# A change to a kernel

A Trainium2 kernel in raw Bass. Each change is traced through the code before it is run; then its result is given, and at the end why.

## The inputs

From the reference program:

~~~python
D_MODEL = 2048
BATCH = 1
SEQ = 256
DEPTH = 1
CHUNK = 64
Q_BLOCK = 128
HEAD_DIM = 128
SB_HEADS = 8
DN_HEADS = 8
SB_WIDTH = SB_HEADS * HEAD_DIM
DN_WIDTH = DN_HEADS * HEAD_DIM
MIX_WIDTH = SB_WIDTH + DN_WIDTH
SHORT_CONV = 4
FFN_CONV = 3
D_FF = 5632
IN_COLS = 3 * SB_WIDTH + 4 * DN_WIDTH + 2 * DN_HEADS
EPS = 1e-6
kernel_name = "sb_gdn_hybrid_convffn_block"
_drawn_inputs = setup_inputs
def setup_inputs(seed: int = 0) -> dict:
    key = jax.random.key(seed)
    ks = jax.random.split(key, 20)
    f32 = jnp.float32
    nrm = lambda k, shape, s: jax.random.normal(k, shape, f32) * s
    gain = lambda k, shape: 1.0 + 0.05 * jax.random.normal(k, shape, f32)
    dt = jnp.exp(jax.random.uniform(ks[5], (DEPTH, DN_HEADS), f32, math.log(1e-3), math.log(1e-1)))
    return {
        "x": jax.random.normal(ks[0], (BATCH, SEQ, D_MODEL), f32),
        "w_in": nrm(ks[1], (DEPTH, D_MODEL, IN_COLS), D_MODEL ** -0.5),
        "sb_out_gain": gain(ks[2], (DEPTH, HEAD_DIM)),
        "dn_conv_w": nrm(ks[3], (DEPTH, SHORT_CONV, 3 * DN_WIDTH), SHORT_CONV ** -0.5),
        "dn_a_log": jnp.log(jax.random.uniform(ks[4], (DEPTH, DN_HEADS), f32, 1.0, 16.0)),
        "dn_dt_bias": dt + jnp.log(-jnp.expm1(-dt)),
        "dn_out_gain": gain(ks[6], (DEPTH, HEAD_DIM)),
        "w_out": nrm(ks[7], (DEPTH, MIX_WIDTH, D_MODEL), MIX_WIDTH ** -0.5),
        "ln_mix_pre": gain(ks[8], (DEPTH, D_MODEL)),
        "ln_mix_post": gain(ks[9], (DEPTH, D_MODEL)),
        "w_up": nrm(ks[10], (DEPTH, D_MODEL, 2 * D_FF), D_MODEL ** -0.5),
        "ffn_conv_w": nrm(ks[11], (DEPTH, FFN_CONV, 2 * D_FF), FFN_CONV ** -0.5),
        "ffn_conv_b": nrm(ks[12], (DEPTH, 2 * D_FF), 0.01),
        "w_down": nrm(ks[13], (DEPTH, D_FF, D_MODEL), D_FF ** -0.5),
        "ln_ffn_pre": gain(ks[14], (DEPTH, D_MODEL)),
        "ln_ffn_post": gain(ks[15], (DEPTH, D_MODEL)),
    }
def setup_inputs(seed=0):
    import zlib
    import numpy as np
    out = dict(_drawn_inputs(seed))
    spreads = {}
    factors = {'dn_out_gain': 2.669, 'ffn_conv_b': 7.09}
    for name, (base, spread) in spreads.items():
        noise = np.random.default_rng([zlib.crc32(name.encode()), seed]).standard_normal(out[name].shape)
        drawn = base * np.exp(spread * noise) if base else spread * noise
        out[name] = __import__('jax').numpy.asarray(drawn.astype(out[name].dtype))
    for name, factor in factors.items():
        out[name] = (out[name] * factor).astype(out[name].dtype)
    return out
~~~

## The kernel

This version passes the check below. Parts that the changes do not touch are left out, as marked.

~~~python
from contextlib import ExitStack
import numpy as np
import concourse.bass as bass
from concourse import mybir
P = 128
T = 256
D = 2048
KT = D // P
DFF = 5632
FT = DFF // P
HEADS = 8
NJ = T // P
# ... lines 13 to 25 left out
FEAT_GROUPS = 10
IN_GROUPS = 14
OUT_GROUPS = 4
SKIPPED = 4 * (IN_GROUPS - FEAT_GROUPS + OUT_GROUPS)
UP_STEPS = FT // GROUP
IN_CHUNKS = IN_GROUPS * 4
OUT_CHUNKS = OUT_GROUPS * 4
UP_CHUNKS = UP_STEPS * 8
NB = D // 512
# ... lines 35 to 50 left out
PLACE = {"ba": 10, "stat": 15, "ba_turn": 17, "scale": 16, "gate": 20, "gcum": 25, "grow": 28}
for _b, _l in enumerate((37, 104)):
    for _g in range(2):
        PLACE["kt", _b, _g] = _l + _g
        PLACE["kk", _b, _g] = _l + 2 + _g
        PLACE["low", _b, _g] = _l + 4 + _g
        PLACE["qk", _b, _g] = _l + 13 + _g
        PLACE["qa", _b, _g] = _l + 14 + _g
        PLACE["qt", _b, _g] = _l + 17 + _g
        PLACE["vt", _b, _g] = _l + 23 + _g
        PLACE["spread", _b, _g] = _l + 32 + _g
    PLACE["store", _b] = _l + 6
    PLACE["k_root", _b] = _l + 22
# ... lines 64 to 71 stand in the diff
PLACE["dexp", 0], PLACE["dexp", 1] = 40, 96
PLACE["osq"] = 111
SB_PLACE = 174
for _r, (_s, _c, _a, _o) in enumerate(((174, 10, 19, 24), (200, 9, 14, 19))):
    for _i in range(BH):
        PLACE["z", BH * _r + _i] = _s + _i // 2
        PLACE["sp", BH * _r + _i] = _s + 2 + _i
        PLACE["c", BH * _r + _i] = _s + _c + _i // 2
        PLACE["av", BH * _r + _i] = _s + _a + _i // 2
        PLACE["ot", BH * _r + _i] = _s + _o + _i // 2
# ... lines 82 to 85 left out
def hybrid_block_kernel(nc, x, x_tok, wts, w_ba, pre_gains, post_gains, head_gains, dn_conv, dn_gate, ffn_cw, ffn_cb,
# ... lines 87 to 92 left out
    with ctx:
# ... lines 94 to 99 left out
        ones = sb("ones", [P, P])
        gains = sb("gains", [P, 2, KT])
        ssq = sb("ssq", [P, 2, NJ, NB])
        stat = sb("stat", [P, 4, NJ])
# ... lines 104 to 108 left out
        mark = sb("mark", [P, 4])
# ... lines 110 to 112 left out
        xfeat = sb("xfeat", [P, KT, T])
        res = xfeat[:, :, :].rearrange("p k t -> p (k t)").rearrange("p (j d) -> p j d", j=NJ)
# ... lines 115 to 119 left out
        xhl = nc.alloc_sbuf_tensor_at("xhl", [P, KT, 2, T], f32r, offset=base)
        down = nc.alloc_sbuf_tensor_at("down", [P, NJ, D], f32, offset=base)
        down_gain = nc.alloc_sbuf_tensor_at("down_gain", [P, D], f32, offset=base + NJ * D * 4)
        down_sq = nc.alloc_sbuf_tensor_at("down_sq", [P, 4, 512], f32, offset=base + (NJ + 1) * D * 4)
        base += KT * 2 * T * 4
# ... lines 125 to 127 left out
        mix = nc.alloc_sbuf_tensor_at("mix_hl", [P, KT, 2, T], f32r, offset=base)
# ... lines 129 to 171 left out
        wba = arena[:, 48 * T:48 * T + KT * 16].rearrange("p (k n) -> p k n", n=16)
        wba_hl = nc.alloc_sbuf_tensor_at("wba_hl", [P, KT, 2, 16], f32r, offset=base + 4 * 49 * T)
# ... lines 174 to 198 left out
        def s(name):
            if name not in T_:
                T_[name] = sem(name)
            return T_[name]
# ... lines 203 to 234 left out
        def _(sp):
            for q in range(NX):
                sp.dma_start(xfeat[:, 4 * q:4 * q + 4, :], x[:, 4 * q:4 * q + 4, :]).then_inc(s(f"x_in{q}"), 16)
                if q == 0:
                    sp.dma_start(raw[:, 0, 0:PIECE], wts[0, :, 0:PIECE]).then_inc(s("first_w"), 16)
                    sp.dma_start(raw[:, 0, PIECE:CHUNK], wts[0, :, PIECE:CHUNK]).then_inc(raw_full[0], 16)
                    continue
                sp.dma_start(raw[:, q, :], wts[q, :, :]).then_inc(raw_full[q], 16)
            sp.dma_start(xcopy, x_tok).then_inc(s("x_copy_in"), 16)
            at = [NX]
            def follow(place):
                while at[0] < min((place + 8) // 4 + RAW - 1, IN_CHUNKS):
                    c = at[0]
                    at[0] += 1
                    sp.wait_ge(lo_ready, 4 * (c + 1 - RAW))
                    sp.dma_start(raw[:, c % RAW, :], wts[c, :, :]).then_inc(raw_full[c % RAW], 16)
            follow(24)
            sp.wait_ge(s("xn_lo"), KT)
            sp.dma_start(res, x_tok).then_inc(s("x_tok_in"), 16)
            follow(PLACE["grow"])
            sp.wait_ge(s("grow_sb"), 1)
            sp.dma_start(gate_rows, grow).then_inc(s("gate_rows_in"), 16)
            sp.wait_ge(s("gate_rows_in"), 16)
            sp.dma_start(dm.rearrange("p h t -> p (h t)"),
                         gate_rows.rearrange("(a n) t -> a (n t)", a=1).to_broadcast([P, HEADS * T])
                         ).then_inc(s("dm_in"), 16)
            for b in range(BATCHES):
                follow(PLACE["store", b] + 1)
                sp.wait_ge(s("low_ready"), 2 * b + 2)
                for i in range(NBLK):
                    rows_ = slice(i * BASE, (i + 1) * BASE)
                    sp.dma_start(scratch[b].rearrange("p (u i) -> p u i", i=BASE)[rows_], ltri[rows_, 0:BH, rows_]
                                 ).then_inc(s("scratch_in"), 16)
                follow(PLACE["store", b] + 5)
                sp.wait_ge(s("scratch_in"), 16 * NBLK * (b + 1))
                for jh in range(2):
                    rows_ = slice(jh * BASE // 2, (jh + 1) * BASE // 2)
                    sp.dma_start(block_l[:, rows_].rearrange("p j u i -> p (j u i)"),
                                 scratch[b].rearrange("(n j) (o x) -> n o j x", j=BASE, o=1)[:, :, rows_, :].rearrange(
                                     "n o j x -> n o (j x)").to_broadcast([NBLK, BASE, BASE * BH * BASE // 2])
                                 ).then_inc(s(f"block_in{jh}"), 16)
            follow(16 * IN_GROUPS)
            with sp.Fori(IN_CHUNKS // RAW, CHUNKS // RAW) as i:
                for slot in range(RAW):
                    sp.wait_ge(lo_ready, i * (4 * RAW) + 4 * (slot + 1 - RAW))
                    sp.dma_start(raw[:, slot, :], wts[bass.ds(i * RAW + slot, 1), :, :].rearrange("a p n -> p (a n)")
# ... lines 281 to 290 stand in the diff
        @block.gpsimd
        def _(pool):
            n = [0]
            def step(ins):
                n[0] += 1
                ins.then_inc(s("pool_step"), 1)
                pool.wait_ge(s("pool_step"), n[0])
            pool.memset(ones[:, :], 1.0).then_inc(s("const_ready"), 1)
# ... lines 299 to 311 left out
            for lv in range(LEVELS):
                w = BASE << lv
                na = P // (2 * w)
                for side in range(2):
                    m = half_columns(checker[:, lv, :], lv, side)
                    first = 0 if side else w
                    step(pool.affine_select(out=m, in_=m, compare_op=ALU.is_ge, fill=0.0, base=-first,
                                            pattern=[[-2 * w, na], [0, w]], channel_multiplier=1))
                    last = pool.affine_select(out=m, in_=m, compare_op=ALU.is_ge, fill=0.0, base=first + w - 1,
# ... lines 321 to 325 left out
            def follow(place):
                while at[0] < place:
                    at[0] += 1
                    g, j = divmod(at[0] - 13, 16)
                    if j < GROUP and 0 <= g < FEAT_GROUPS:
                        n_ = 4 * g + j
                        pool.wait_ge(bank_free, n_ + 5)
                        if n_ == 0:
                            pool.wait_ge(s("x_scale"), 1)
                        tile = proj[:, GROUP_TILE[g] + j, :]
                        query = 1 if 32 <= GROUP_TILE[g] < 40 else 0
                        pool.tensor_tensor(tile, tile, token_scale[:, query, :], ALU.mult).then_inc(s("scaled"), 1)
# ... lines 338 to 389 left out
            UG = (IN_CHUNKS + OUT_CHUNKS) // 4
            def up_scale(g):
                for q in range(GROUP):
                    pool.wait_ge(bank_free, g * 4 + (q + 5 - SKIPPED))
# ... lines 394 to 401 left out
                                       ALU.subtract).then_inc(s("act_lo"), 1)
            up_scale(UG)
            with pool.Fori(0, UP_STEPS - 1) as i:
                up_scale(i * 2 + (UG + 1))
                act_lo(i)
# ... lines 407 to 415 stand in the diff
                slot, quarter = (i // 4) % RAW, i % 4
                if isinstance(g, int) and g == 0 and i == 0:
                    act_e.wait_ge(s("first_w"), 16)
                elif quarter == 0 or isinstance(g, int) and g == 0 and i == 1:
                    act_e.wait_ge(raw_full[slot], (g + i // 16) * 16 + 16)
                act_e.wait_ge(piece_used, g * 16 + (i + 1))
                nc.scalar.activation(w_hi[:, i % RING, :], raw[:, slot, quarter * PIECE:(quarter + 1) * PIECE], ACT.Copy
                                     ).then_inc(hi_ready, 1)
            def halves(n, j, b, used):
                act_e.wait_ge(piece_used, used)
                act_e.wait_ge(bank_free, n + 1)
                nc.scalar.activation(halfs[j % 4], ps[b][:, T:2 * T], ACT.Copy).then_inc(half_ready, 1)
            def group_halves(g, j, skipped):
                halves(g * 4 + (j - skipped), j, j, g * 16 + (RING + 12 + j + 1))
            def slots(g, a, b):
                for r in range(a, b):
                    if r < 16:
                        split(g, AHEAD + r)
                    if r >= 13:
                        group_halves(g, r - 13, SKIPPED)
            act_e.dma_start(gains[:, :, :], pre_gains).then_inc(s("gains_in"), 16)
            def token_evac(g):
                n_ = g - FEAT_GROUPS
                for j in range(NJ):
# ... lines 440 to 443 left out
                    dst, func = (vtok, ACT.Copy) if n_ < 2 else (ztok, ACT.Silu)
                    nc.scalar.activation(dst[:, j, 512 * (n_ % 2):512 * (n_ % 2) + 512], ps[token_banks(g)[j]][:, :], func,
                                         scale=stat[:, 3, j:j + 1]).then_inc(s("tok_evac"), 1)
            at = [-1]
            def follow(place):
                while at[0] < place:
                    at[0] += 1
                    p = at[0]
                    g, r = divmod(p, 16)
                    if p < 16 * IN_GROUPS:
                        split(g, AHEAD + r)
                    if (p - 13) % 16 < GROUP and 13 <= p < 16 * FEAT_GROUPS + 1:
                        group_halves((p - 13) // 16, (p - 13) % 16, 0)
                    if 1 <= g <= CONV_GROUPS:
                        if r + 1 in CONV_AT[g - 1]:
                            conv_first(g - 1, CONV_AT[g - 1].index(r + 1))
                    if p in SILU_PLACE:
                        c = SILU_PLACE.index(p)
                        t0 = GROUP_TILE[c]
                        act_e.wait_ge(s("conv_done"), 4 * c + 4)
                        nc.scalar.activation(proj[:, t0:t0 + 4, :], conv[:, :, :], ACT.Silu).then_inc(s("silu_done"), 1)
                    if r == 0 and g > FEAT_GROUPS:
                        token_evac(g - 1)
            def conv_first(c, j):
# ... lines 468 to 473 left out
                nc.scalar.activation(conv[:, j, :], proj[:, t, :], ACT.Copy, scale=dcw[:, 3, t:t + 1]
                                     ).then_inc(s("conv_first"), 1)
            def input_hi(q, part=range(4)):
                act_e.wait_ge(s(f"x_in{q}"), 16)
                for k in (4 * q + kk for kk in part):
                    nc.scalar.activation(xhl[:, k, 0, :], xfeat[:, k, :], ACT.Copy, scale=gains[:, 0, k:k + 1]
                                         ).then_inc(s("xn_hi"), 1)
            act_e.wait_ge(s("const_ready"), 1)
            nc.scalar.activation(mark[:, 2:3], ones[:, 0:1], ACT.Copy)
            act_e.wait_ge(s("gains_in"), 16)
            input_hi(0, range(2))
            split(0, 0)
            input_hi(0, range(2, 4))
            for i in range(1, 4):
                split(0, i)
            act_e.dma_start(wba[:, :, :], w_ba).then_inc(s("wba_in"), 16)
            act_e.dma_start(dcw[:, :, :], dn_conv).then_inc(s("small_in"), 16)
            act_e.dma_start(gate[:, 0:2, :], dn_gate).then_inc(s("gate_in"), 16)
            act_e.dma_start(hgains[:, :, :], head_gains).then_inc(s("small_in"), 16)
            input_hi(1)
# ... lines 494 to 507 stand in the diff
                    act_e.wait_ge(s("x_sq"), j)
                follow(7 + 2 * j)
                nc.scalar.activation(xsq, xcopy[:, j, :], ACT.Square, accum_out=stat[:, 3, j:j + 1]).then_inc(s("x_sq"), 1)
            follow(11)
            act_e.wait_ge(s("row_inv"), 1)
            nc.scalar.activation(stat[:, 3, :], stat[:, 3, :], ACT.Sqrt).then_inc(s("row_root"), 1)
# ... lines 514 to 522 left out
            nc.scalar.activation(col[:, BETA, :], col[:, B_RAW, :], ACT.Exp, scale=-1.0).then_inc(s("gate_act"), 1)
            step(nc.scalar.activation(col[:, E_A, :], col[:, A_RAW, :], ACT.Abs))
            step(nc.scalar.activation(col[:, E_A, :], col[:, E_A, :], ACT.Exp, scale=-1.0))
# ... lines 526 to 530 left out
            def decay(b):
# ... lines 532 to 535 left out
                nc.scalar.activation(dm1[b], dm1[b], ACT.Exp, scale=-1.0).then_inc(s("dexp"), 1)
# ... lines 537 to 541 left out
            for b in range(BATCHES):
                h0 = BH * b
                for g in range(2):
# ... lines 545 to 549 left out
                    for r in range(0, 4, 2):
                        u = 4 * g + r
                        nc.scalar.activation(kd[:, u // 2, :], ps[4 + g][:, r * P:(r + 1) * P], ACT.Copy,
                                             scale=c_(KE, 8 * b + u))
# ... lines 554 to 574 left out
                nc.scalar.activation(col[:, KN, block_n(b)], col[:, KN, block_n(b)], ACT.Sqrt).then_inc(s("k_root"), 1)
                for g in range(2):
# ... lines 577 to 580 left out
                    for r in range(4):
                        u = 4 * g + r
                        h, j = h0 + u // 2, u % 2
                        ins = nc.scalar.activation(proj[:, 16 + h, j * P:(j + 1) * P], ps[6 + g][:, r * P:(r + 1) * P],
                                                   ACT.Copy, scale=c_(KC if j else KN, 8 * b + u))
                    ins.then_inc(s("vt_sb"), 1)
                def scaled_columns(dst, bank, name, j, done):
                    for i in range(BH):
                        cs = slice(i * P, (i + 1) * P)
                        ins = nc.scalar.activation(dst(i), bank[:, cs], ACT.Copy, scale=c_(name, 8 * b + 2 * i + j))
# ... lines 591 to 596 left out
                nc.scalar.activation(state, ps[5][:, :], ACT.Copy).then_inc(s("s_sb"), 1)
# ... lines 598 to 600 left out
                nc.scalar.activation(halves_of[:, :, 0, :], ps[4].rearrange("p (i n) -> p i n", n=P), ACT.Copy
# ... lines 602 to 609 left out
                nc.scalar.activation(v_new[1], ps[5][:, :], ACT.Copy).then_inc(s("v1_sb"), 1)
# ... lines 611 to 616 left out
            nc.scalar.activation(col[:, RS, :], col[:, RS, :], ACT.Sqrt).then_inc(s("o_root"), 1)
            def sb_exp(h):
# ... lines 619 to 622 left out
                nc.scalar.activation(SP[h % BH], SP[h % BH], ACT.Exp, scale=-1.0).then_inc(s("sb_e"), 1)
# ... lines 624 to 637 left out
            def sb_hi(h):
                follow(PLACE["ot", h] + 1)
                act_e.wait_ge(s("ot_mm"), h + 1)
                nc.scalar.activation(mix[:, 4 + h, 0, :], ZB[h % BH][:, T:2 * T], ACT.Copy).then_inc(s("sb_hi"), 1)
            def z_hi(b, g):
                act_e.wait_ge(s("zturn_mm"), 2 * b + g + 1)
                slot = (12 if b else 0) + 2 * g
                nc.scalar.activation(mix[:, slot:slot + 2, 0, :],
                                     ps[2 * b + g].rearrange("p (i t) -> p i t", t=T), ACT.Copy).then_inc(s("z_hi"), 1)
            for r in range(BATCHES):
                heads = range(BH * r, BH * r + BH)
                for h in heads:
                    follow(PLACE["sp", h] - 1)
# ... lines 651 to 662 left out
                nc.scalar.activation(col[:, SO, block_n(r)], col[:, SO, block_n(r)], ACT.Sqrt).then_inc(s("so_root"), 1)
# ... lines 664 to 670 left out
            follow(16 * IN_GROUPS)
            UG = IN_GROUPS + OUT_GROUPS
            def out_squares(c, tokens):
                for j in tokens:
                    if j == 0:
                        act_e.wait_ge(s("tok_mm"), IN_GROUPS - FEAT_GROUPS + c + 1)
                    else:
                        act_e.wait_ge(piece_used, RING + 16 * (IN_GROUPS + c + 1))
                    nc.scalar.activation(out_sq[:, 2 * c + j, :], ps[2 * c + j][:, :], ACT.Square, accum_out=ssq[:, 0, j, c:c + 1]
                                         ).then_inc(s("m_sq"), 1)
            def mixer_root(j):
                act_e.wait_ge(s("m_part"), 1)
                act_e.wait_ge(s("m_sq"), NJ * (NB - 1) + j + 1)
                nc.scalar.activation(stat[:, 0, j:j + 1], ssq[:, 0, j, NB - 1:NB], ACT.Sqrt, scale=1.0 / D,
                                     bias=part_sum[:, 0, j:j + 1]).then_inc(s("row_root"), 1)
            def first_hi(j):
                for i in range(2):
                    act_e.wait_ge(s("ht_mm" if j else "first_mm"), i + 1)
                    for kk in range(2):
                        k = 2 * i + kk
                        nc.scalar.activation(xhl[:, k, 0, j * P:(j + 1) * P],
                                             ps[4 + i][:, (2 * kk + j) * P:(2 * kk + j + 1) * P], ACT.Copy,
                                             scale=gains[:, 1, k:k + 1]).then_inc(s("hn_hi" if j else "first_hi"), 1)
            for c in range(NB):
                for r in range(16):
# ... lines 696 to 698 left out
                    if c < NB - 1 or r < 15:
                        split(IN_GROUPS + c, AHEAD + r)
# ... lines 701 to 706 left out
                    if c == NB - 1 and r == 4:
                        nc.scalar.activation(mark[:, 3:4], ones[:, 0:1], ACT.Sqrt)
            out_squares(NB - 1, (1,))
            mixer_root(1)
            split(UG, AHEAD - 1)
            first_hi(1)
            split(UG, AHEAD)
            def hidden_hi(c):
                for i in range(2):
                    act_e.wait_ge(s("ht_mm"), 2 * c + i + 1)
                    for kk in range(2):
                        k = 4 * c + 2 * i + kk
                        nc.scalar.activation(xhl[:, k, 0, :], ps[4 + 2 * (c % 2) + i][:, kk * T:(kk + 1) * T], ACT.Copy,
                                             scale=gains[:, 1, k:k + 1]).then_inc(s("hn_hi"), 1)
            slots(UG, 1, 2)
            hidden_hi(1)
            slots(UG, 2, 5)
            hidden_hi(2)
            slots(UG, 5, 8)
            hidden_hi(3)
            slots(UG, 8, 9)
            act_e.wait_ge(s("h_ready"), NJ * NB)
            act_e.wait_ge(s("m_sq"), NJ * NB)
            for j in range(NJ):
                nc.scalar.activation(hsq[:, j, :], res[:, j, :], ACT.Square, accum_out=stat[:, 1, j:j + 1]).then_inc(s("h_sq"), 1)
            slots(UG, 9, 13)
            act_e.wait_ge(s("row_inv"), 2)
            nc.scalar.activation(stat[:, 1, :], stat[:, 1, :], ACT.Sqrt).then_inc(s("row_root"), 1)
            slots(UG, 13, 17)
            UC = IN_CHUNKS + OUT_CHUNKS
# ... lines 737 to 741 left out
            def act_hi(i, q):
                act_e.wait_ge(s("prod_ready"), i * 4 + (q + 5))
                nc.scalar.activation(act[:, bass.ds(i * 4 + q, 1), 0, :].rearrange("p a t -> p (a t)"),
                                     prod[:, q % 2, :], ACT.Copy).then_inc(s("act_hi"), 1)
# ... lines 746 to 757 left out
            with act_e.Fori(0, UP_STEPS - 1) as i:
                gate_slots(i, i * 2 + (UG + 1))
                with_work(i * 2 + (UG + 2), lambda q: act_hi(i, q))
            gate_slots(UP_STEPS - 1, UG + 2 * UP_STEPS - 1)
# ... lines 762 to 764 left out
            def down_squares(c, tokens):
                for j in tokens:
                    if j == 0:
                        act_e.wait_ge(s("tok_mm"), IN_GROUPS - FEAT_GROUPS + OUT_GROUPS + c + 1)
# ... lines 769 to 782 left out
            nc.scalar.activation(stat[:, 0, :], stat[:, 1, :], ACT.Sqrt)
            for n_ in range(AHEAD + 15, NB * FT):
                down_split(n_)
                c, r = divmod(n_ - AHEAD - 2, FT)
                if c and r == 0:
                    down_squares(c - 1, range(NJ))
            for j in range(NJ):
                down_squares(NB - 1, (j,))
                act_e.wait_ge(s("f_part"), 1)
# ... lines 792 to 801 stand in the diff
            n = [0]
            def step(ins):
                n[0] += 1
                ins.then_inc(s("dve_step"), 1)
                dve.wait_ge(s("dve_step"), n[0])
            def split(g, i):
# ... lines 808 to 811 left out
            def added(n_, j, b, out_):
                dve.wait_ge(half_ready, n_ + 1)
                return V.tensor_tensor(out_, ps[b][:, 0:T], halfs[j % 4], ALU.add).then_inc(bank_free, 1)
            V.memset(mark[:, 0:1], 0.0).then_inc(bank_free, 4)
            V.memset(mark[:, 1:2], 0.0).then_inc(piece_used, RING)
            at = [-1]
            def conv_tile(c, j):
# ... lines 819 to 821 left out
                for lag in range(1, 4):
                    if lag > 1:
                        dve.wait_ge(s("conv_step"), 2 * n_ + lag - 1)
                    V.scalar_tensor_tensor(conv[:, j, lag:T], proj[:, t, 0:T - lag], dcw[:, 3 - lag, t:t + 1],
                                           conv[:, j, lag:T], ALU.mult, ALU.add
                                           ).then_inc(s("conv_done") if lag == 3 else s("conv_step"), 1)
            def follow(place):
                while at[0] < place:
                    at[0] += 1
                    p = at[0]
                    g, r = divmod(p, 16)
                    if p < 16 * IN_GROUPS:
                        split(g, AHEAD + r)
                    if (p - 13) % 16 < GROUP and 13 <= p < 16 * FEAT_GROUPS + 1:
                        g_, j = divmod(p - 13, 16)
                        added(4 * g_ + j, j, j, proj[:, GROUP_TILE[g_] + j, :])
                    if 1 <= g <= CONV_GROUPS and r in CONV_AT[g - 1]:
                        conv_tile(g - 1, CONV_AT[g - 1].index(r))
            def input_lo(q, part=range(4)):
                for k in (4 * q + kk for kk in part):
                    dve.wait_ge(s("xn_hi"), k + 1)
                    V.scalar_tensor_tensor(xhl[:, k, 1, :], xfeat[:, k, :], gains[:, 0, k:k + 1],
                                           xhl[:, k, 0, :].bitcast(f32), ALU.mult, ALU.subtract).then_inc(s("xn_lo"), 1)
            input_lo(0, range(2))
            split(0, 0)
            input_lo(0, range(2, 4))
            for i in range(1, 4):
                split(0, i)
            input_lo(1)
# ... lines 851 to 858 stand in the diff
                            ).then_inc(s("wba_lo"), 1)
            dve.wait_ge(s("const_ready"), 2)
            step(V.tensor_reduce(block_row, ident[:, :].rearrange("p (b i) -> p i b", i=BASE),
                                 mybir.AxisListType.X, ALU.add))
            follow(10)
            dve.wait_ge(s("x_sq"), NJ)
            step(V.tensor_scalar(stat[:, 3, :], stat[:, 3, :], 1.0 / D, EPS, ALU.mult, ALU.add))
            V.reciprocal(stat[:, 3, :], stat[:, 3, :]).then_inc(s("row_inv"), 1)
            follow(12)
            dve.wait_ge(s("row_root"), 1)
            for j in range(NJ):
                V.tensor_scalar(xdiag[:, j, :], ident[:, :], stat[:, 3, j:j + 1], None, ALU.mult).then_inc(s("x_diag"), 1)
# ... lines 871 to 873 left out
            V.tensor_tensor(ba_both[0:16, :], ba_both[0:16, :], ps[5][0:16, T:2 * T], ALU.add).then_inc(s("ba_sum"), 1)
            follow(PLACE["scale"])
# ... lines 876 to 883 left out
            for j in range(NJ):
                step(V.tensor_scalar(part[:, :, j], ps[6][:, 64 * j + 16:64 * j + 32], stat[:, 3, j:j + 1], None, ALU.mult))
            for j in range(NJ):
                step(V.scalar_tensor_tensor(logit[:, :, j], ps[6][:, 64 * j:64 * j + 16], stat[:, 3, j:j + 1],
                                            part[:, :, j], ALU.mult, ALU.add))
# ... lines 889 to 892 left out
            V.tensor_tensor(by_head(A_RAW), by_head(A_RAW), per_head(gate[:, 1, :]), ALU.add).then_inc(s("ba_sb"), 1)
            follow(PLACE["gate"])
            dve.wait_ge(s("gate_act"), 2)
            step(V.tensor_scalar(col[:, BETA, :], col[:, BETA, :], 1.0, None, ALU.add))
            step(V.reciprocal(col[:, BETA, :], col[:, BETA, :]))
            dve.wait_ge(s("gate_act"), 3)
            step(V.scalar_tensor_tensor(col[:, GATE, :], col[:, A_RAW, :], 0.0, col[:, LN_A, :], ALU.max, ALU.add))
# ... lines 900 to 916 left out
            for b in range(BATCHES):
# ... lines 918 to 921 left out
                step(V.tensor_reduce(col[:, KK, bn], qa[:, :, :], mybir.AxisListType.X, ALU.add))
                step(V.tensor_scalar(col[:, KN, bn], col[:, KK, bn], EPS, None, ALU.add))
# ... lines 924 to 926 left out
                for g in range(2):
# ... lines 928 to 939 left out
                    V.tensor_tensor(v, v, ltri[:, BH + 2 * g:BH + 2 * g + 2, :], ALU.add).then_inc(s("low_ready"), 1)
# ... lines 941 to 949 left out
                for i in range(1, BASE):
# ... lines 951 to 963 left out
                    V.tensor_reduce(base_cols[:, :, i:i + 1].rearrange("p u o -> p (u o)"), terms[:, :, 0:i + 1],
                                    mybir.AxisListType.X, ALU.add).then_inc(s("base_row"), 1)
# ... lines 966 to 978 left out
                for lv in range(LEVELS):
# ... lines 980 to 987 left out
                    V.tensor_tensor(v0, v0, half_columns(y, lv, 0), ALU.add)
                    ins = V.tensor_tensor(v1, v1, half_columns(y, lv, 1), ALU.add)
# ... lines 990 to 993 left out
                    else:
                        for to, up in ((turned[:, BH:UNITS, :], 1), (turned[:, 0:BH, :], 0)):
                            if lv == LEVELS - 1 and not up:
                                continue
# ... lines 998 to 1010 left out
                for i in range(BH):
                    v = proj[:, 16 + h0 + i, P:T]
                    ins = V.scalar_tensor_tensor(v, ps[6][:, i * P:(i + 1) * P], c_(NEG_CEG, 8 * b + 2 * i + 1), v,
                                                 ALU.mult, ALU.add)
# ... lines 1015 to 1019 left out
                V.tensor_tensor(v, v, ps[6].rearrange("p (i n) -> p i n", n=P), ALU.add).then_inc(s("o1_sb"), 1)
# ... lines 1021 to 1039 left out
            def z_lo(b, g):
                dve.wait_ge(s("z_hi"), 2 * b + g + 1)
                slot = (12 if b else 0) + 2 * g
                V.tensor_tensor(mix[:, slot:slot + 2, 1, :], ps[2 * b + g].rearrange("p (i t) -> p i t", t=T),
                                mix[:, slot:slot + 2, 0, :].bitcast(f32), ALU.subtract).then_inc(s("z_lo"), 1)
# ... lines 1045 to 1073 left out
            UG = IN_GROUPS + OUT_GROUPS
# ... lines 1075 to 1082 left out
            def residual(src, row, j, a_, b_, ready):
                v, r_ = src[:, j, a_:b_], res[:, j, a_:b_]
                V.scalar_tensor_tensor(r_, v, stat[:, row, j:j + 1], r_, ALU.mult, ALU.add).then_inc(s(ready), 1)
            def hidden(j, c):
                residual(mixo, 0, j, c * 512, (c + 1) * 512, "h_ready")
            def partial_sum(a, squares_, done):
                dve.wait_ge(s(squares_), NJ * (NB - 1))
                step(V.tensor_reduce(part_sum[:, a, :], ssq[:, a, :, 0:NB - 1], mybir.AxisListType.X, ALU.add))
                V.tensor_scalar(part_sum[:, a, :], part_sum[:, a, :], 1.0 / D, EPS, ALU.mult, ALU.add).then_inc(s(done), 1)
            def mixer_stat(j):
                dve.wait_ge(s("row_root"), j + 2)
                step(V.reciprocal(stat[:, 0, j:j + 1], stat[:, 0, j:j + 1]))
            def first_lo(j):
                for i in range(2):
                    dve.wait_ge(s("hn_hi" if j else "first_hi"), 2 * i + 2)
                    for kk in range(2):
                        k, t = 2 * i + kk, slice(j * P, (j + 1) * P)
                        V.scalar_tensor_tensor(xhl[:, k, 1, t], ps[4 + i][:, (2 * kk + j) * P:(2 * kk + j + 1) * P],
                                               gains[:, 1, k:k + 1], xhl[:, k, 0, t].bitcast(f32), ALU.mult, ALU.subtract
                                               ).then_inc(s("hn_lo" if j else "first_lo"), 1)
            def hidden_lo(c):
                for i in range(2):
                    dve.wait_ge(s("hn_hi"), 4 * c + 2 * i + 2)
                    for kk in range(2):
                        k = 4 * c + 2 * i + kk
                        V.scalar_tensor_tensor(xhl[:, k, 1, :], ps[4 + 2 * (c % 2) + i][:, kk * T:(kk + 1) * T],
                                               gains[:, 1, k:k + 1], xhl[:, k, 0, :].bitcast(f32), ALU.mult, ALU.subtract
                                               ).then_inc(s("hn_lo"), 1)
            dve.wait_ge(s("out_gain_in"), 16)
            dve.wait_ge(s("z_mm"), HEADS)
            for c in range(NB):
                for r in range(16 if c < NB - 1 else 17 - AHEAD):
# ... lines 1115 to 1120 left out
                    split(IN_GROUPS + c, AHEAD + r)
                    if c == 0 and r == 3:
                        z_mix(1)
                    if c == 0 and r in (7, 8):
                        z_lo(1, r - 7)
# ... lines 1126 to 1128 left out
            split(UG, 1)
            first_lo(0)
            split(UG, 2)
            split(UG, 3)
# ... lines 1133 to 1138 left out
            split(UG, 4)
            hidden(0, 2)
            split(UG, 5)
            hidden_lo(1)
            hidden(1, 2)
            split(UG, 6)
            dve.wait_ge(s("m_evac"), NJ * NB)
            hidden(0, 3)
            split(UG, 7)
            hidden_lo(2)
            hidden(1, 3)
            for r in range(8, 12):
                split(UG, r)
            hidden_lo(3)
            split(UG, 12)
            for r in range(7, 12):
                split(UG, AHEAD + r)
            dve.wait_ge(s("h_sq"), NJ)
            inverse(stat[:, 1, :])
            split(UG, AHEAD + 12)
            dve.wait_ge(s("row_root"), 4)
            for j in range(NJ):
                V.tensor_scalar(diag[:, j, :], ident[:, :], stat[:, 1, j:j + 1], None, ALU.mult).then_inc(s("h_diag"), 1)
            dve.wait_ge(s("fhist_ready"), 1)
            for q in range(GROUP):
                if q:
                    split(UG, AHEAD + 12 + q)
                added(UG * 4 + q - SKIPPED, q, q, fhist[:, q, 2:2 + T])
            dve.wait_ge(s("h_sum"), 1)
            V.tensor_copy(token_scale[:, 0, :], ps[4][:, 0:T]).then_inc(s("h_scale"), 1)
            UC = IN_CHUNKS + OUT_CHUNKS
            dve.wait_ge(s("ffn_in"), 32)
            def ffn_conv(i, part, q):
# ... lines 1172 to 1178 left out
                for k in range(3):
                    src = fhist[:, q, k:k + T]
                    if k == 0:
                        ins = V.tensor_scalar(fconv[:, b, :], src, fcw[:, 0, col], fcb[:, col], ALU.mult, ALU.add)
                    else:
                        dve.wait_ge(s("fconv_step"), i * 24 + (12 * part + 3 * q + k))
                        ins = V.scalar_tensor_tensor(fconv[:, b, :], src, fcw[:, k, col], fconv[:, b, :],
                                                     ALU.mult, ALU.add)
# ... lines 1187 to 1194 left out
            def up_group(g, work, steps):
# ... lines 1196 to 1200 left out
                if steps is not None:
                    dve.wait_ge(s("fconv_step"), steps)
                for q in range(GROUP):
                    if q:
                        split(g, AHEAD + 12 + q)
                    added(g * 4 + (q - SKIPPED), q, q, fhist[:, q, 2:2 + T])
            V.memset(mark[:, 0:1], 0.0).then_inc(s("gelu_done"), 2)
            V.memset(mark[:, 1:2], 0.0).then_inc(s("prod_ready"), 4)
            V.memset(mark[:, 2:3], 0.0).then_inc(s("act_lo"), 2)
# ... lines 1210 to 1218 left out
            def down_tile(c, j):
                dve.wait_ge(s("f_sq"), NJ * c + j + 1)
                cols_ = slice(c * 512, (c + 1) * 512)
                V.tensor_tensor(down[:, j, cols_], ps[down_bank(c, j)][:, :], down_gain[:, cols_], ALU.mult
                                ).then_inc(s("f_evac"), 1)
# ... lines 1224 to 1229 left out
            for j in range(NJ):
                if j == 0:
                    partial_sum(1, "f_sq", "f_part")
                if j == NJ - 1:
                    down_tile(NB - 1, j)
                dve.wait_ge(s("row_root"), j + 5)
                V.reciprocal(stat[:, 2, j:j + 1], stat[:, 2, j:j + 1]).then_inc(s("y_inv"), 1)
# ... lines 1237 to 1245 stand in the diff
                    residual(down, 2, j, c * 512, (c + 1) * 512, "y_ready")
        @block.tensor
        def _(pe):
            M = nc.tensor.matmul
            def tile_piece(g, r, skipped, operand=None):
                q, j = divmod(r, GROUP)
                pe.wait_ge(lo_ready, g * 16 + (r + 1))
                if q == 0:
                    pe.wait_ge(bank_free, g * 4 + (j + 1 - skipped))
                def high(kk):
                    k = CHUNK_K * q + kk
                    return M(ps[j][:, :], w_hi[:, r % RING, kk * P:(kk + 1) * P], xhl[:, k, :, :].rearrange("p a t -> p (a t)"),
                             start=(k == 0), stop=(k == KT - 1), skip_group_check=True)
                def low(kk):
                    return M(ps[j][:, 0:T], w_lo[:, r % RING, kk * P:(kk + 1) * P], xhl[:, CHUNK_K * q + kk, 0, :],
                             start=False, stop=False, skip_group_check=True)
                for kk in range(0, CHUNK_K, 2):
                    if operand is not None:
                        operand(kk)
                    high(kk)
                    low(kk)
                    low(kk + 1)
                    last = high(kk + 1)
                last.then_inc(piece_used, 1)
            def group(g):
                for r in range(16):
                    tile_piece(g, r, SKIPPED)
            def token_piece(p, hl, banks, first, last_):
                pe.wait_ge(lo_ready, p + 1)
                for j in range(NJ):
                    bank, t = ps[banks[j]], slice(j * P, (j + 1) * P)
                    M(bank[:, :], hl[:, 0, t], w_hi[:, p % RING, :], start=first, stop=False, skip_group_check=True)
                    M(bank[:, :], hl[:, 0, t], w_lo[:, p % RING, :], start=False, stop=False, skip_group_check=True)
                    ins = M(bank[:, :], hl[:, 1, t], w_hi[:, p % RING, :], start=False, stop=last_,
                            skip_group_check=True)
                    if last_ and j == 0:
                        ins.then_inc(s("tok_mm"), 1)
                ins.then_inc(piece_used, 1)
            def first_piece():
                pe.wait_ge(hi_ready, 1)
                pe.wait_ge(bank_free, 1)
                for kk in range(0, CHUNK_K, 2):
                    pe.wait_ge(s("xn_lo"), kk + 2)
                    for k in (kk, kk + 1):
# ... lines 1290 to 1292 left out
                    for k in (kk, kk + 1):
# ... lines 1294 to 1297 left out
            def follow(place):
                while at[0] < min(place, 16 * IN_GROUPS):
                    g, r = divmod(at[0], 16)
                    at[0] += 1
                    if g == 0 and r == 0:
                        first_piece()
                        continue
                    if g == 0 and r % 4 == 0:
                        pe.wait_ge(s("xn_lo"), r + 4)
                    if g < FEAT_GROUPS:
                        tile_piece(g, r, 0)
                        continue
                    if r == 0 and g < FEAT_GROUPS + 2:
                        pe.wait_ge(bank_free, 4 * FEAT_GROUPS + 2 + 2 * (g - FEAT_GROUPS))
                    elif r == 0:
                        pe.wait_ge(s("tok_evac"), 2 * (g - FEAT_GROUPS - 1))
                    token_piece(16 * g + r, xhl[:, r, :, :], token_banks(g), r == 0, r == KT - 1)
            pe.wait_ge(s("const_ready"), 1)
            for _ in range(FIRST_WARM):
                M(ps[7][:, :], ones[:, :], ones.rearrange("p (a c) -> p a c", a=1).to_broadcast([P, 4, P]), start=True, stop=True)
            for q in range(4):
# ... lines 1319 to 1321 left out
                for k in range(4 * q, 4 * q + 4):
                    last = M(ps[5][0:32, :], wba_hl[:, k, :, :].rearrange("p a n -> p (a n)"),
                             xhl[:, k, :, :].rearrange("p a t -> p (a t)"), start=(k == 0), stop=(k == KT - 1),
                             skip_group_check=True)
            last.then_inc(s("ba_mm"), 1)
            follow(PLACE["stat"])
            pe.wait_ge(s("const_ready"), 1)
            pe.wait_ge(s("x_diag"), NJ)
            M(ps[4][:, 0:T], ones[:, :], xdiag.rearrange("p j c -> p (j c)"), start=True, stop=True).then_inc(s("x_sum"), 1)
# ... lines 1331 to 1340 left out
            M(ps[6][:, 16:32], ones[:, :], col[:, GATE, :], start=True, stop=True).then_inc(s("gcum_mm"), 1)
# ... lines 1342 to 1367 left out
            for b in range(BATCHES):
# ... lines 1369 to 1380 left out
                for g in range(2):
                    follow(PLACE["kk", b, g])
# ... lines 1383 to 1477 left out
                    sb_av(h)
                for h in heads:
                    sb_ot(h)
            follow(PLACE["zturn", 0])
            pe.wait_ge(s("tok_evac"), 6)
            for g in range(2):
                z_turn(0, g)
            follow(16 * IN_GROUPS)
            def out_piece(c, k):
                token_piece(16 * (IN_GROUPS + c) + k, mix[:, k, :, :], (2 * c, 2 * c + 1), k == 0, k == KT - 1)
            def by_token_tile(pieces, banks, between=None):
                for j in range(NJ):
                    bank, t = ps[banks[j]], slice(j * P, (j + 1) * P)
                    for i, (p, hl) in enumerate(pieces):
                        last_ = i == len(pieces) - 1
                        if j == 0:
                            pe.wait_ge(lo_ready, p + 1)
                        M(bank[:, :], hl[:, 0, t], w_hi[:, p % RING, :], start=False, stop=False, skip_group_check=True)
                        M(bank[:, :], hl[:, 0, t], w_lo[:, p % RING, :], start=False, stop=False, skip_group_check=True)
                        ins = M(bank[:, :], hl[:, 1, t], w_hi[:, p % RING, :], start=False, stop=last_,
                                skip_group_check=True)
                        if j and i == 4 and between is not None:
                            between()
                        if j:
                            ins.then_inc(piece_used, 1)
# ... lines 1503 to 1510 stand in the diff
                    pe.wait_ge(s("z_lo"), 3 + (k - 12) // 2)
                if k in (6, 7):
                    if k == 6:
                        pe.wait_ge(s("tok_evac"), 8)
                    z_turn(1, k - 6)
                out_piece(0, k)
            for c in range(1, NB):
                for k in range(KT if c < NB - 1 else KT - RING):
                    out_piece(c, k)
            UC = IN_CHUNKS + OUT_CHUNKS
            UG = UC // 4
            def hidden_t(c, i, tokens):
                for kk in range(2):
                    for j in tokens:
                        k = 4 * c + 2 * i + kk
                        last = nc.tensor.transpose(ps[4 + 2 * (c % 2) + i][:, (2 * kk + j) * P:(2 * kk + j + 1) * P],
                                                   res[:, j, k * P:(k + 1) * P], ident[:, :])
                return last
            def hidden_tiles(c):
                pe.wait_ge(s("h_ready"), HIDDEN_AT[c])
                if c >= 2:
                    pe.wait_ge(s("hn_lo"), 4 * (c - 1))
# ... lines 1533 to 1541 left out
            def first_piece(r, j):
                t = slice(j * P, (j + 1) * P)
                pe.wait_ge(lo_ready, UG * 16 + (r + 1))
                pe.wait_ge(bank_free, UG * 4 + (r + 1 - SKIPPED))
# ... lines 1546 to 1552 left out
                for k in range(0, CHUNK_K, 2):
                    pe.wait_ge(s("hn_lo" if j else "first_lo"), k + 2)
# ... lines 1555 to 1560 left out
            by_token_tile([(16 * (IN_GROUPS + NB - 1) + k, mix[:, k, :, :]) for k in range(KT - RING, KT)],
                          (2 * NB - 2, 2 * NB - 1), first_turn)
            for r in range(GROUP):
                first_piece(r, 0)
                if r == 2:
                    pe.wait_ge(s("h_ready"), 3)
                    for i in range(2):
# ... lines 1568 to 1579 stand in the diff
            M(ps[4][:, 0:T], ones[:, :], diag.rearrange("p j c -> p (j c)"), start=True, stop=True
              ).then_inc(s("h_sum"), 1)
            with pe.Fori(UC // 4 + 1, UC // 4 + 2 * UP_STEPS) as g:
                group(g)
            DC = UC + UP_CHUNKS
            pe.wait_ge(s("act_lo"), FT - 4 + 2)
            pe.wait_ge(s("h_scale"), 1)
            for c in range(NB):
                if c == 2:
                    pe.wait_ge(bank_free, DC + 4 - SKIPPED)
                for k in range(FT if c < NB - 1 else FT - RING):
                    if c == 0 and k == FT - 4:
                        pe.wait_ge(s("act_lo"), FT + 2)
                    token_piece(4 * DC + c * FT + k, act[:, k, :, :], (down_bank(c, 0), down_bank(c, 1)), k == 0,
# ... lines 1594 to 1617 left out
def kernel(**inputs):
# ... lines 1619 to 1626 left out
    w_ba = w_in[:, proj_cols:].reshape(KT, P, 16).transpose(1, 0, 2)
    rows = lambda v: _np.broadcast_to(v, (P, v.shape[-1]))
    arrays = {
        "x": a["x"][0].reshape(T, KT, P).transpose(2, 1, 0),
# ... lines 1631 to 1652 left out
~~~

## The check

Each version is built for the chip and then run in the instruction-level simulator with its race detector on. The run must end, and the outputs must be finite and agree with the reference within bounds. A version can fail by a data race, a semaphore race, a deadlock, NaN or inf, wrong values, a read of memory that it has not written, or a refusal by the build. The simulator fills memory that was never written with NaN and refuses most reads of bytes that still belong to an earlier tile.

## Change 1, to the kernel above

~~~diff
--- before.py
+++ after.py
@@ -64,8 +64,8 @@
     for _i in range(BASE):
         PLACE["row", _b, _i] = _l + 17 + _i
     for _i in range(LEVELS):
-        PLACE["x", _b, _i] = _l + (39, 47, 52)[_i]
-        PLACE["y", _b, _i] = _l + (43, 49, 55)[_i]
+        PLACE["x", _b, _i] = _l + (39, 47, 53)[_i]
+        PLACE["y", _b, _i] = _l + (43, 50, 55)[_i]
     for _name, _n in (("z0", 57), ("s", 59), ("o0", 59), ("ks", 61), ("qs", 61), ("z1", 63), ("o1", 65), ("rs", 67)):
         PLACE[_name, _b] = _l + _n
 PLACE["dm", 0], PLACE["dm", 1] = 34, 92
@@ -281,10 +281,7 @@
                                  ).then_inc(raw_full[slot], 16)
             for j in range(NJ):
                 for c in range(NB):
-                    if j == NJ - 1 and c == 1:
-                        sp.wait_ge(s("y_pool"), 1)
-                    else:
-                        sp.wait_ge(s("y_ready"), NB * j + c + 1 - (j == NJ - 1 and c > 1))
+                    sp.wait_ge(s("y_ready"), NB * j + c + 1)
                     sp.dma_start(out[:, j, c * 512:(c + 1) * 512], res[:, j, c * 512:(c + 1) * 512]
                                  ).then_inc(out_done, 16)
             sp.wait_ge(out_done, 16 * NJ * NB)
@@ -407,9 +404,6 @@
                 up_scale(i * 2 + (UG + 2))
             up_scale(UG + 2 * UP_STEPS - 1)
             act_lo(UP_STEPS - 1)
-            pool.wait_ge(s("y_scaled"), 1)
-            v = res[:, NJ - 1, 512:1024]
-            pool.tensor_tensor(v, v, down[:, NJ - 1, 512:1024], ALU.add).then_inc(s("y_pool"), 1)
         @block.scalar
         def _(act_e):
             def split(g, i):
@@ -494,14 +488,16 @@
             split(0, 4)
             split(0, 5)
             input_hi(2)
-            follow(1)
-            input_hi(3)
-            follow(4)
+            follow(2)
+            for half_ in range(2):
+                input_hi(3, range(2 * half_, 2 * half_ + 2))
+                follow(3 + half_)
             act_e.dma_start(fcw[:, :, :], ffn_cw).then_inc(s("ffn_in"), 16)
             act_e.dma_start(fcb[:, :], ffn_cb).then_inc(s("ffn_in"), 16)
             act_e.wait_ge(s("wba_in"), 16)
             nc.scalar.activation(wba_hl[:, :, 0, :], wba[:, :, :], ACT.Copy).then_inc(s("wba_hi"), 1)
             follow(7)
+            nc.scalar.activation(mark[:, 3:4], ones[:, 0:1], ACT.Sqrt)
             act_e.wait_ge(s("x_copy_in"), 16)
             for j in range(NJ):
                 if j:
@@ -792,10 +788,6 @@
                 act_e.wait_ge(s("f_sq"), NJ * (NB - 1) + j + 1)
                 nc.scalar.activation(stat[:, 2, j:j + 1], ssq[:, 1, j, NB - 1:NB], ACT.Sqrt, scale=1.0 / D,
                                      bias=part_sum[:, 1, j:j + 1]).then_inc(s("row_root"), 1)
-            act_e.wait_ge(s("y_inv"), NJ)
-            act_e.wait_ge(s("f_evac"), NJ * (NB - 1) + 1)
-            v = down[:, NJ - 1, 512:1024]
-            nc.scalar.activation(v, v, ACT.Copy, scale=stat[:, 2, NJ - 1:NJ]).then_inc(s("y_scaled"), 1)
         @block.vector
         def _(dve):
             V = nc.vector
@@ -851,8 +843,10 @@
             split(0, 4)
             split(0, 5)
             input_lo(2)
-            follow(1)
-            input_lo(3)
+            follow(2)
+            for half_ in range(2):
+                input_lo(3, range(2 * half_, 2 * half_ + 2))
+                follow(3 + half_)
             follow(6)
             dve.wait_ge(s("wba_hi"), 1)
             V.tensor_tensor(wba_hl[:, :, 1, :], wba[:, :, :], wba_hl[:, :, 0, :].bitcast(f32), ALU.subtract
@@ -1237,9 +1231,7 @@
                 dve.wait_ge(s("y_inv"), j + 1)
                 dve.wait_ge(s("f_evac"), NJ * (NB - 1) + j)
                 for c in range(NB):
-                    if c == 1:
-                        if j == NJ - 1:
-                            continue
+                    if c == 1 and j < NJ - 1:
                         down_tile(NB - 1, j)
                     if c == NB - 1:
                         dve.wait_ge(s("f_evac"), NJ * (NB - 1) + j + 1)
@@ -1503,8 +1495,8 @@
                         elif last_:
                             ins.then_inc(s("tok_mm"), 1)
             for k in range(KT):
-                if k == 0:
-                    pe.wait_ge(s("z_lo"), 2)
+                if k in (0, 2):
+                    pe.wait_ge(s("z_lo"), k // 2 + 1)
                 elif 4 <= k < 12:
                     pe.wait_ge(s("sb_lo"), k - 3)
                 elif k >= 12 and k % 2 == 0:
@@ -1568,12 +1560,12 @@
                         hidden_t(0, i, (1,)).then_inc(s("ht_mm"), 1)
             for r in range(GROUP):
                 first_piece(r, 1)
-                if r == 1:
+                if r == 0:
                     hidden_tiles(1)
+            def hidden_operand(r):
+                return lambda kk: pe.wait_ge(s("hn_lo"), r + kk + 2)
             for r in range(GROUP, 16):
-                if r % 4 == 0:
-                    pe.wait_ge(s("hn_lo"), r + 4)
-                tile_piece(UG, r, SKIPPED)
+                tile_piece(UG, r, SKIPPED, hidden_operand(r) if r % 4 == 0 else None)
                 if r in (4, 7):
                     hidden_tiles(2 if r == 4 else 3)
             pe.wait_ge(s("h_diag"), NJ)
~~~

### Trace

1. The diff, hunk by hunk.
 - PLACE: level-2 "x" moves from 52 to 53 and level-1 "y" from 49 to 50, for both batches.
 - sync: every output store waits `y_ready` NB*j+c+1. The `y_pool` wait goes.
 - gpsimd: the add into `res[:, 1, 512:1024]` and its `y_scaled` wait go.
 - scalar start: `input_hi(3)` is split in halves around `follow(2)`, `follow(3)` and `follow(4)`. A one-column Sqrt into `mark[:, 3:4]` is added.
 - scalar end: the scaling of `down[:, 1, 512:1024]` and its waits on `y_inv` and `f_evac` go.
 - vector start: `input_lo(3)` is split the same way.
 - vector end: c == 1 is no longer skipped for j = 1.
 - tensor, out projection: `z_lo` >= 2 at k = 0 becomes >= 1 at k = 0 and >= 2 at k = 2. This touches `mix` slots 0 to 3 and, through the pieces, `ps[0]` and `ps[1]`.
 - tensor, up projection: `hidden_tiles(1)` comes after r == 0, and the `hn_lo` waits move inside `tile_piece`.

2. PLACE. For batch 0 (`_l` = 37) the order is x0 76, y0 80, x1 84, y1 87, x2 90, y2 92, z0 94. For batch 1 (104) it is 143, 147, 151, 154, 157, 159, 161. Both stay strictly ascending, and `follow` only advances. Does a later place starve an engine? The weight pieces passed earlier depend on splits and ring slots, and each move is one to one place and stays between its neighbours. The level bodies are left out. Nothing printed breaks.

3. Start-up halves. Splits 0 to 5 precede `follow`, so AHEAD is 6. ACT issues splits 6, 7 and 8, then `xn_hi` for k = 12, 13, split 9, k = 14, 15, split 10. DVE mirrors this with waits `xn_hi` k + 1 = 13 to 16. PE needs `xn_lo` 16 at r = 12 (`r + 4`). The last half lies behind split 9 only, and pieces 0 to 9 need at most `xn_lo` 12. The ba matmuls also need `wba_lo`, issued after `follow(6)`, which is later than either half. SP overwrites xfeat through `res` only after `xn_lo` KT. No cycle arises.

4. The added Sqrt reads `ones[:, 0:1]`, written under `const_ready` 1, for which ACT has waited. `mark` has 4 columns, so column 3 exists. Its other printed writer is ACT itself, in the last out group, with many cross-engine round trips between. That closes it.

5. The output tail. Is the single loop still consistent? For j = 0 DVE waits `row_root` 5, makes `y_inv` 1, waits `f_evac` 6, then does c = 0, `down_tile(3, 0)` giving 7, c = 1, c = 2, the wait for 7, and c = 3. For j = 1 `down_tile(3, 1)` gives 8 before the reciprocal; then `y_inv` 2, `f_evac` 7, and c = 0, 1, 2, 3 with a wait for 8 before the last. `c == 1 and j < NJ - 1` keeps `down_tile(3, 1)` from being repeated for j = 1. `y_ready` runs 1 to 8, and SP waits 1 to 8 in the same order. All users printed for `y_pool` and `y_scaled` are gone together. The tail is sound.

6. Up projection operands. For r = 4, `r + kk + 2` gives 6 before k = 4, 5 and 8 before k = 6, 7. `hidden_lo(1)` adds one `hn_lo` per k on top of the 4 from `first_lo(1)`. For r = 8 the waits are 10 and 12, for r = 12 they are 14 and 16. `operand(kk)` stands before `high(kk)`, both lows and `high(kk + 1)`, so each pair is covered. `hidden_tiles(2)` wants `hn_lo` 4 and `hidden_tiles(3)` wants 8, both already met.

7. `hidden_tiles(1)` one piece earlier. It waits for `h_ready` HIDDEN_AT[1] and writes `ps[6]` and `ps[7]`. Its further waits are left out, as is HIDDEN_AT. Because those waits travel with the call, the move itself removes none of them; no fault is shown.

8. The `z_lo` wait as a data guard. `z_lo(b, g)` for b = 0 writes slots 2g and 2g + 1. Count 1 covers slots 0 and 1, used by k = 0, 1; count 2 covers slots 2 and 3, used from k = 2. `mix` is read correctly.

9. The same wait as a PSUM guard. `z_hi(0, g)` and `z_lo(0, g)` both read `ps[2 * b + g]`, hence `ps[0]` for g = 0 and `ps[1]` for g = 1. `out_piece(0, 0)` passes banks `(2 * c, 2 * c + 1)` = (0, 1). `token_piece` walks both j in its first piece: three matmuls into `ps[0]`, then `M(bank[:, :], hl[:, 0, t], w_hi...)` into `ps[1]` with start = True. So piece k = 0 overwrites `ps[1]`, while `z_lo` >= 1 says only that `ps[0]` has been read. The old wait of 2 covered both banks.

10. Does another wait order `z_lo(0, 1)` before that write? The piece waits `lo_ready` p + 1 = 16*14 + 1 = 225. DVE makes piece 224 at place 218, because 224 - 6 = 218. PE issues `z_turn(0, g)` only after the sb_ot calls of the second round, whose places are 219 and 220, and after `follow(PLACE["zturn", 0])`. With DVE on mirrored places, the split for piece 224 precedes `z_lo(0, 1)`, so 225 proves nothing about it. `tok_evac` 6 comes before the turns, `tok_evac` 8 only at k = 6, and `follow(16 * IN_GROUPS)` ends with `lo_ready` 224. `bank_free` is not waited on here. The exact DVE position of `z_lo(0, 1)` is in left-out lines; only if it stood before split 224 would `lo_ready` order it.

11. Consequence. With `z_lo` at 1, PE may start on `ps[1]` while DVE reads it in `z_lo(0, 1)`. The read by `z_hi(0, 1)` is likewise not implied by count 1. The Trainium skill's PSUM page says that TensorE writing a bank and quadrant while another engine reads it raises a collision, with no arbitration. If the write lands first, mix slots 2 and 3 also get wrong values.

12. Weighing. The tail, start-up, Sqrt and `hn_lo` edits close. The remaining fault is the loosened `z_lo` wait: correct for `mix`, one bank short for `ps[1]`. The forecast is a data race on PSUM bank 1 between the first out-projection piece and the evacuation of the second z turn. The doubt left is the unseen DVE place of `z_lo(0, 1)`.

Verdict before the run: it fails with a data race (chance of passing: 25 in 100).

### Result

The version failed with a data race.

~~~text
PsumBankConflict: PSUM bank conflict (core 0): PE WRITE(bank1) and the earlier Activation READ(bank1) both use PSUM bank 1, partitions 0-31, and nothing orders them: the earlier instruction is Activation instruction #490 and engine PE is only synchronized with Activation instructions through #489.
Prior Instruction I-1655 : ACT Activation wait:S[zturn_mm]>=2 out=[dt.float32r@mix_hl_55_set+1024:[[8192, 128], [512, 2], [1, 256]]] in=[dt.float32@bank1_set:[[512, 128], [1, 512]], 0, 1, 0] func=ActivationFunctionType.Copy  update:S[z_hi]++1
Current Instruction I-7465 :  PE Matmult out=[dt.float32@bank1_set:[[512, 128], [1, 512]]] in=[dt.float32r@w_hi_set:[[4096, 128], [1, 512]], dt.float32r@mix_hl_55_set+128:[[8192, 128], [1, 128]]] start_tensor_calc=True stop_tensor_calc=False tile_size=(128, 128) tile_position=(0, 0) 
~~~

## Trying a fix

Steps 9 to 11 found this fault. The message's PE write of bank1 is the ps[1] half of the first out piece; its earlier reader is Activation #490, z_hi(0, 1), waiting zturn_mm >= 2. z_lo >= 1 orders PE only through #489.

~~~diff
--- before.py
+++ after.py
@@ -1496,6 +1496,6 @@
                             ins.then_inc(s("tok_mm"), 1)
             for k in range(KT):
-                if k in (0, 2):
-                    pe.wait_ge(s("z_lo"), k // 2 + 1)
+                if k == 0:
+                    pe.wait_ge(s("z_lo"), 2)
                 elif 4 <= k < 12:
                     pe.wait_ge(s("sb_lo"), k - 3)
~~~

z_lo 2 follows both DVE reads, and z_lo(0, 1) itself waits for z_hi 2, so both readers of ps[1] precede the first write. Slots 0 to 3 of mix are covered too, and the wait at k = 2 becomes needless. The kernel that passed had this wait, so no new cycle arises. The risk left is a second fault behind the first, in the moved places or in the earlier hidden_tiles(1), whose bodies are partly left out. Chance of passing: 88 in 100.

The patched version passed the check.

The pass confirms that waiting for `z_lo` 2 before piece 0 cures the fault in the simulator; the patched version was not run on a chip. It orders more than needed: the three j = 0 matmuls write only `ps[0]`, so that overlap and the whole `z_lo` hunk are given up. "so no new cycle arises" did not follow from a kernel without the other edits; the run shows it. No run tested a kept hunk alone.

## Why change 1 failed

The deciding rule comes from the message and from the Trainium skill's PSUM page: accesses by two engines to one bank and quadrant must be ordered. That page says the chip does not arbitrate and that colliding reads mostly return wrong data, so an overlap would harm a chip run (not run). Before the change, the wait for `z_lo` 2 protected both banks, because count 2 follows `z_lo(0, 1)`, which waits for `z_hi` 2.

The trace in hindsight. Step 9 decided it, and it holds. Step 11 put the DVE read first and the ACT read second; the message names the ACT read, and the trace covers both.

Step 10 rested on left-out DVE lines and on assumed mirrored places. The result settles its doubt for ACT: no other wait orders that read before the write. The exact DVE place of `z_lo(0, 1)` stays unseen. The patched version keeps the other edits, so its pass supports the closings of steps 2 to 7 together and in the simulator only.

To carry over. When a wait on an evacuation count is lowered to start a consumer earlier, check it as a guard of the PSUM banks the consumer writes as well as of the data it reads, including every bank its first piece opens.
